# A change to a kernel

A Trainium2 kernel in raw Bass. Each change is traced through the code before it is run; then its result is given, and at the end why.

## The inputs

From the reference program:

~~~python
D_MODEL = 1024
BATCH = 1
SEQ = 512
DEPTH = 1
HG_HEADS = 4
HG_DIM = 128
HG_WIDTH = HG_HEADS * HG_DIM
CHUNK = 64
ATT_Q_HEADS = 8
ATT_KV_HEADS = 2
ATT_HEAD_DIM = 64
ATT_GROUP = ATT_Q_HEADS // ATT_KV_HEADS
ATT_WIDTH = ATT_Q_HEADS * ATT_HEAD_DIM
KV_WIDTH = ATT_KV_HEADS * ATT_HEAD_DIM
WINDOW = 128
BLOCK = 128
NUM_BUCKETS = 32
MAX_DISTANCE = 128
D_FF = 2816
N_MOD = 9
EPS = 1e-6
MIX_WIDTH = HG_WIDTH + ATT_WIDTH
IN_SPLITS = (HG_WIDTH, HG_WIDTH, HG_WIDTH, HG_WIDTH, HG_WIDTH, ATT_WIDTH, KV_WIDTH, KV_WIDTH)
D_IN = sum(IN_SPLITS)
kernel_name = "hybrid_hgrn2_swa_macaron_encoder"
_drawn_inputs = setup_inputs
def setup_inputs(seed: int = 0) -> dict:
    key = jax.random.key(seed)
    ks = jax.random.split(key, 16)
    L, D, F = DEPTH, D_MODEL, D_FF
    nrm = jax.random.normal
    return {
        "x": nrm(ks[0], (BATCH, SEQ, D), jnp.float32),
        "c": nrm(ks[1], (BATCH, D), jnp.float32),
        "w_ada": nrm(ks[2], (L, D, N_MOD * D), jnp.float32) * 0.02,
        "b_ada": nrm(ks[3], (L, N_MOD * D), jnp.float32) * 0.02,
        "norm_g": 1.0 + 0.02 * nrm(ks[4], (L, 3, D), jnp.float32),
        "w_ffn1_in": nrm(ks[5], (L, D, 2 * F), jnp.float32) * D ** -0.5,
        "w_ffn1_out": nrm(ks[6], (L, F, D), jnp.float32) * F ** -0.5,
        "w_ffn2_in": nrm(ks[7], (L, D, 2 * F), jnp.float32) * D ** -0.5,
        "w_ffn2_out": nrm(ks[8], (L, F, D), jnp.float32) * F ** -0.5,
        "w_mix_in": nrm(ks[9], (L, D, D_IN), jnp.float32) * D ** -0.5,
        "w_mix_out": nrm(ks[10], (L, MIX_WIDTH, D), jnp.float32) * MIX_WIDTH ** -0.5,
        "hgrn_lb": nrm(ks[11], (2, L + 1, HG_WIDTH), jnp.float32),
        "hgrn_norm_g": 1.0 + 0.02 * nrm(ks[12], (L, HG_WIDTH), jnp.float32),
        "qk_norm_g": 1.0 + 0.02 * nrm(ks[13], (L, 2, ATT_HEAD_DIM), jnp.float32),
        "attn_sink": 0.5 * nrm(ks[14], (L, ATT_Q_HEADS), jnp.float32),
        "rel_bias": 0.5 * nrm(ks[15], (NUM_BUCKETS, ATT_Q_HEADS), jnp.float32),
    }
def setup_inputs(seed=0):
    import zlib
    import numpy as np
    out = dict(_drawn_inputs(seed))
    spreads = {}
    factors = {'b_ada': 2.725,
     'norm_g': 7.524,
     'hgrn_lb': 4.606,
     'hgrn_norm_g': 8.0,
     'qk_norm_g': 8.0,
     'attn_sink': 8.0,
     'rel_bias': 4.103}
    for name, (base, spread) in spreads.items():
        noise = np.random.default_rng([zlib.crc32(name.encode()), seed]).standard_normal(out[name].shape)
        drawn = base * np.exp(spread * noise) if base else spread * noise
        out[name] = __import__('jax').numpy.asarray(drawn.astype(out[name].dtype))
    for name, factor in factors.items():
        out[name] = (out[name] * factor).astype(out[name].dtype)
    return out
~~~

## The kernel

This version passes the check below. Parts that the changes do not touch are left out, as marked.

~~~python
import math
from contextlib import ExitStack
import concourse.bass as bass
import numpy as np
from concourse import mybir
P = 128
TOK = 512
D = 1024
DT = D // P
TT = TOK // P
FF = 2816
FT = FF // P
FPAIRS = FT // 2
HH = 4
QH, KVH, DH = 8, 2, 64
GRP = QH // KVH
AW = QH * DH
HW_ = HH * P
D_IN = 5 * HW_ + AW + 2 * KVH * DH
WIN = 128
NB, MAXD = 32, 128
EPS = 1e-6
NEG = -1e30
ROW = 512
# ... lines 25 to 37 left out
R_QKG = 116
Z_FF, Z_FB, Z_Q, Z_AQ, Z_AK, Z_AV, Z_I, Z_G = 0, 4, 8, 12, 16, 17, 18, 22
LEVELS = 8
def bucket_table():
    table = np.zeros((NB + 1, ROW), np.float32)
    for i in range(ROW):
# ... lines 44 to 47 left out
        half = NB // 2
# ... lines 49 to 66 left out
def build(nc, x, c, w_ada, b_ada, norm_g, w_ffn1_in, w_ffn1_out, w_ffn2_in, w_ffn2_out,
# ... lines 68 to 72 left out
    AX = mybir.AxisListType
# ... lines 74 to 80 left out
    def at(name, shape, dt, offset):
        return nc.alloc_sbuf_tensor_at(name, shape, dt, offset=offset)
    def take(nbytes):
        here = top[0]
        top[0] += (nbytes + 63) // 64 * 64
        return here
    KB = 1024
# ... lines 88 to 94 left out
    O_RAW0, O_RAW1 = take(8 * KB), take(8 * KB)
# ... lines 96 to 101 left out
    ada_acc = at("ada_acc", [P, D], f32, o_ada + 16 * KB)
# ... lines 103 to 106 left out
    ident = at("ident", [P, P], f32, take(512))
    ones = at("ones", [P, P], f32, take(512))
    masks = at("masks", [P, LEVELS, P], mybir.dt.uint8, take(1024))
    vec = at("vec", [P, P], f32, take(512))
    modv = at("modv", [P, 9 * DT], f32, take(288))
    cact = at("cact", [P, DT], f32, take(32))
    fac = at("fac", [P, 3, DT], f32, take(96))
    gates = at("gates", [P, 3, DT], f32, take(96))
    eps_t = at("eps_t", [P, 1], f32, take(4))
    ind_qk = at("ind_qk", [P, 18], f32, take(72))
    lb_t = at("lb_t", [P, 8, 8], f32, take(256))
    lbv, omlb = lb_t[:, 6, :], lb_t[:, 7, :]
    sink_r = at("sink_r", [1, QH], f32, take(32))
# ... lines 120 to 125 stand in the diff
    rms0 = at("rms0", [P, 3, TT], f32, take(48))
    wbias = at("wbias", [P, 2, 2], f32, take(16))
    wb0 = at("wb0", [P, 4], f32, take(16))
    sel_b = at("sel_b", [10, 2, P], f32r, take(1024))
    region = take(0)
    region += (o_hi - region) % 2048
    x_nat = at("x_nat", [P, TT, D], f32, region + 64 * KB)
    scale_in = [at(f"scale_in{i}", [P, DT, 2 * P], f32, o) for i, o in enumerate((o_hi, o_lo + 8 * KB))]
    scale_half = [at(f"scale_half{i}", [P, 4, TOK], f32, o) for i, o in enumerate((o_hi + 8 * KB, o_ada))]
# ... lines 135 to 140 stand in the diff
    xn = at("xn", [P, TT, D], f32, region + 48 * KB)
    table = at("table", [NB + 1, ROW], f32, o_ada + 16 * KB)
    rows = at("rows", [P, P], f32, region + 82 * KB + 512)
    c_row = at("c_row", [DT, P], f32, region + 82 * KB)
    row8 = at("row8", [QH, ROW], f32, region + 80 * KB)
# ... lines 146 to 185 left out
    with ctx:
        bank = [ctx.enter_context(nc.psum_tensor(f"bank{i}", [P, TOK], f32)) for i in range(8)]
        def sem(name):
            return ctx.enter_context(nc.semaphore(name))
# ... lines 190 to 197 left out
        whi_done, wlo_done, stage_done = sem("whi_done"), sem("wlo_done"), sem("stage_done")
        consts_loaded, c_loaded, c_step = sem("consts_loaded"), sem("c_loaded"), sem("c_step")
        bias_consts = sem("bias_consts")
        rows_loaded = sem("rows_loaded")
        masks_loaded = sem("masks_loaded")
        x_loaded = [sem("x_loaded0"), sem("x_loaded1")]
# ... lines 204 to 210 stand in the diff
        first_split, first_used = sem("first_split"), sem("first_used")
        s_step, s_mm, shift_out = sem("s_step"), sem("s_mm"), sem("shift_out")
        p0_raw, wb_step, wb_sum, wb_done = (sem(n) for n in ("p0_raw", "wb_step", "wb_sum", "wb_done"))
        bias_mm, rowpad_done = sem("bias_mm"), sem("rowpad_done")
        bias_stored, rows_stored = sem("bias_stored"), sem("rows_stored")
        bias_loaded = [sem("bias_loaded0"), sem("bias_loaded1")]
        sink_step = sem("sink_step")
        lb_dve, lb_exp, qg_done = sem("lb_dve"), sem("lb_exp"), sem("qg_done")
# ... lines 219 to 221 left out
        class Norm:
            def __init__(self, r):
# ... lines 224 to 228 left out
                self.rt = sem(f"n{r}_rt")
                self.rinv, self.t = sem(f"n{r}_rinv"), sem(f"n{r}_t")
                self.hi, self.lo = sem(f"n{r}_hi"), sem(f"n{r}_lo")
                if r:
                    self.sq, self.ss = sem(f"n{r}_sq"), sem(f"n{r}_ss")
                    self.acc, self.bc = sem(f"n{r}_acc"), sem(f"n{r}_bc")
# ... lines 235 to 240 left out
        norms = [Norm(r) for r in range(3)]
        x_upd = [sem(f"x_upd{r}") for r in range(3)]
        fac_done = [sem(f"fac_done{r}") for r in range(3)]
# ... lines 244 to 304 left out
        XN_BANK = (4, 5, 6, 4, 5, 6, 4, 5)
        block = ctx.enter_context(nc.Block())
        @block.sync
        def _(sp):
            wa = w_ada[0].rearrange("(k p) m -> p k m", p=P)
            def load_scale(q, piece):
                sp.dma_start(scale_in[q][:, 4 * piece:4 * piece + 4, :],
                             wa[:, 4 * piece:4 * piece + 4, D + 2 * P * q:D + 2 * P * (q + 1)]
                             ).then_inc(first_ready[2 * q + piece], 16)
            def load_scale_half(piece):
                sp.dma_start(scale_half[piece][:], wa[:, 4 * piece:4 * piece + 4, D + TOK:2 * D]
                             ).then_inc(first_ready[4 + piece], 16)
            def load_shift(half, piece):
                sp.dma_start(shift_in[half][piece][:], wa[:, 4 * piece:4 * piece + 4, half * TOK:(half + 1) * TOK]
                             ).then_inc(first_ready[2 * half + piece], 16)
            def load_ada(v, kk):
                sp.wait_ge(acc_step, 8 * v + 2 * (kk - 1))
                sp.dma_start(ada[kk % 2][:], wa[:, 2 * kk:2 * kk + 2, bass.ds(v * D, D)]
                             ).then_inc(ada_ready[kk % 2], 16)
            def load_w(n, tiles, ready):
                dst = (w_first[n] if n < 2 else raw[n % 2])[:].rearrange("p (k m) -> p k m", k=DT)
                col = n % 2 * FF + n // 2 * 2 * P
                sp.dma_start(dst[:, tiles, :], ffns[0].w_in[:, tiles, col:col + 2 * P]).then_inc(ready, 16)
# ... lines 328 to 339 stand in the diff
            load_scale(1, 1)
            load_w(1, everything, raw_ready[1])
            load_scale_half(0)
            load_scale_half(1)
            sp.wait_ge(whi_done, 1)
            load_w(2, everything, raw_ready[0])
# ... lines 346 to 356 stand in the diff
            def load_ffn(f, with_ada):
                def load_in(i, u):
                    if f.r and isinstance(i, int) and (i, u) == (1, 0):
                        sp.wait_ge(norms[f.r].wacc, 1)
                    slot_free(f.n0 + 2 * i + u)
                    sp.dma_start(raw[u][:].rearrange("p (k m) -> p k m", k=DT),
                                 f.w_in[:, :, bass.ds(u * FF + i * (2 * P), 2 * P)]).then_inc(raw_ready[u], 16)
# ... lines 364 to 366 left out
                if with_ada:
                    sp.wait_ge(shift_out, 2)
# ... lines 369 to 404 left out
            sp.dma_start(masks[:], masks_c.ap()).then_inc(masks_loaded, 16)
            wmi = w_mix_in[0].rearrange("(k p) m -> p k m", p=P)
            wq = wmi[:, :, 5 * HW_:5 * HW_ + AW].rearrange("p k (g j d) -> p k g j d", g=KVH, j=GRP)
            for m in range(M_MIXIN):
                n = N_MIXIN + m
                if m == 2:
                    sp.wait_ge(norms[1].wacc, 1)
                slot_free(n)
                dst = raw[n % 2][:].rearrange("p (k m) -> p k m", k=DT)
                if 2 * m in (Z_AQ, Z_AQ + 2):
                    for jj in range(2):
                        for g in range(KVH):
                            col = jj * P + g * DH
                            sp.dma_start(dst[:, :, col:col + DH], wq[:, :, g, 2 * m - Z_AQ + jj, :]
                                         ).then_inc(raw_ready[n % 2], 16)
                else:
                    if 2 * m < Z_Q:
                        col = HW_ + 2 * m * P
                    elif 2 * m < Z_AQ:
                        col = (2 * m - Z_Q) * P
                    elif 2 * m == Z_AK:
                        col = 5 * HW_ + AW
                    else:
                        col = 3 * HW_ + (2 * m - Z_I) * P
# ... lines 429 to 458 left out
        def _(pool):
# ... lines 460 to 480 left out
            def norm_pool(nm):
                for q in range(1, nm.pool_adds):
                    pool.wait_ge(nm.sq, q + 1)
                    if q > 1:
                        pool.wait_ge(nm.acc, q - 1)
                    d, before = nm.order[q], nm.order[q - 1]
                    nc.gpsimd.tensor_tensor(sq[:, d, :], sq[:, d, :], sq[:, before, :], ALU.add).then_inc(nm.acc, 1)
            weight_bias(norms[1])
            norm_pool(norms[1])
            pool.wait_ge(acc_step, 72)
            nc.gpsimd.memset(a_diag[:], 0.0).then_inc(a_zero, 1)
            nc.gpsimd.memset(av[:, :, :, DH:DH + 1], 1.0).then_inc(a_zero, 1)
            pool.wait_ge(hg_prep, 16)
            nc.gpsimd.tensor_tensor(k_sum[:], zt(Z_FF, HH), zt(Z_FB, HH), ALU.add).then_inc(k_added, 1)
# ... lines 495 to 498 left out
        def _(a):
            sc = nc.scalar
            def whi(n, reg=None):
                m = n if reg is None else reg + n
                a.wait_ge(raw_ready[n % 2], raw_value(n) if reg is None else 8 * reg + raw_value(n))
                if n >= 2:
                    a.wait_ge(stage_done, m - 1)
                src = w_first[n] if reg is None and n < 2 else raw[n % 2]
                sc.activation(w_hi[n % 2][:], src[:], ACT.Copy).then_inc(whi_done, 1)
            for f in ffns:
                a.sem_inc(f.silu, 1 if f.r else 2)
            a.wait_ge(pool_set, 3)
            sc.activation(warm[:, 1:2], eps_t[:], ACT.Silu)
            a.wait_ge(pool_set, 5)
            for r0, src in ((R_BADA, b_ada.rearrange("o (r q) -> (o r) q", q=P)),
# ... lines 514 to 516 left out
                a.dma_start(rows[r0:r0 + src.shape[0], :], src).then_inc(rows_loaded, 16)
            for half in range(2):
                a.dma_start(rows[R_QKG:R_QKG + 2, half * DH:(half + 1) * DH], qk_norm_g[0]).then_inc(rows_loaded, 16)
            a.dma_start(sink_r[:], attn_sink).then_inc(bias_consts, 16)
            a.dma_start(table[:], table_c.ap()).then_inc(bias_consts, 16)
            a.dma_start(relb[0:NB, :], rel_bias).then_inc(bias_consts, 16)
            a.wait_ge(c_step, 1)
            sc.activation(cact[:], bank[2][:, 0:DT], ACT.Silu).then_inc(c_step, 1)
            sc.activation(warm[:, 2:3], eps_t[:], ACT.Sqrt)
            def square(t):
                a.wait_ge(x_loaded[t // 2], 16)
                sc.activation(xn[:, t, :], x_nat[:, t, :], ACT.Square, accum_out=rms0[:, 0, t:t + 1]).then_inc(xsq_done, 1)
            def evac_x(d):
                a.wait_ge(x_tr, d + 1)
                sc.activation(xT[:, d, :], bank[X_BANK[d]][:], ACT.Copy).then_inc(xT_act, 1)
            def first_hi(d):
                a.wait_ge(xn_tr, d + 1)
                a.wait_ge(fac_done[0], (1, 1, 2, 2, 3, 3, 3, 3)[d])
                sc.activation(h_hi[:, d, :], bank[XN_BANK[d]][:], ACT.Copy, scale=fac[:, 0, d:d + 1]
                              ).then_inc(norms[0].hi, 1)
            def first_t(d):
                a.wait_ge(norms[0].lo, d + 1)
                sc.activation(tmod[:, d, :], bank[XN_BANK[d]][:], ACT.Copy, scale=fac[:, 0, d:d + 1]
# ... lines 540 to 557 stand in the diff
            first_hi(0)
            first_hi(1)
            a.wait_ge(raw_ready[0], 16)
# ... lines 561 to 572 stand in the diff
            evac_x(3)
            evac_x(4)
            first_hi(4)
            first_hi(5)
            first_t(4)
            first_hi(6)
            first_t(5)
            first_hi(7)
# ... lines 581 to 592 left out
            for cc in range(2):
                ins = sc.activation(act[:, cc, :], bank[2 + cc][:], ACT.Copy)
            ins.then_inc(p0_raw, 1)
            whi(3)
            a.wait_ge(shift_out, 2)
            for d in range(4, DT):
                shifted_hi(d)
# ... lines 600 to 606 stand in the diff
                            bias_rows.unsqueeze(0).to_broadcast([P, QH * ROW])).then_inc(bias_stored, 16)
            def norm_square(nm, q):
                a.wait_ge(x_upd[nm.r - 1], q + 1)
                d = nm.order[q]
                sc.activation(sq[:, d, :], xT[:, d, :], ACT.Square).then_inc(nm.sq, 1)
            def norm_scaled(nm, q):
                a.wait_ge(x_upd[nm.r - 1], q + 1)
                a.wait_ge(fac_done[nm.r], 1)
                d = nm.order[q]
                sc.activation(nm.u_hi[:, d, :], xT[:, d, :], ACT.Copy, scale=fac[:, nm.r, d:d + 1]).then_inc(nm.uhi, 1)
            def load_sqrt():
                sc.activation(warm[:, 0:1], eps_t[:], ACT.Sqrt)
            def norm_root(nm):
                a.wait_ge(nm.ss, 1)
                sc.activation(rt4[:], nm.bank[:, 0:P], ACT.Sqrt, bias=eps_t[:], scale=1.0 / D).then_inc(nm.rt, 1)
            def norm_hi(nm):
                for q, d in enumerate(nm.order):
                    a.wait_ge(nm.t, q + 1)
                    if q == DT - 1:
                        sc.activation(rinv[:], nm.factor[:], ACT.Copy).then_inc(nm.rt, 1)
# ... lines 627 to 630 left out
                    sc.activation(h_hi[:, d, :], tmod[:, d, :], ACT.Identity,
                                  bias=modv[:, 3 * nm.r * DT + d:3 * nm.r * DT + d + 1]).then_inc(nm.hi, 1)
            def ffn_act(f, last):
# ... lines 634 to 637 left out
                first = 0
                if f.r:
                    nm, first = norms[f.r], 1
# ... lines 641 to 646 left out
                else:
# ... lines 648 to 655 left out
                    first = 2
# ... lines 657 to 814 left out
            def o_root(h):
                a.wait_ge(oh_ss, h + 1)
                sc.activation(rto[:, h, :], bank[h][:], ACT.Sqrt, bias=eps_t[:], scale=1.0 / P).then_inc(oh_rt, 1)
            def o_hi(h):
                a.wait_ge(oh_m, h + 1)
                sc.activation(h_hi[:, h, :], z[:, Z_Q + h, :], ACT.Copy).then_inc(mx_hi, 1)
# ... lines 821 to 839 left out
            for q, d in enumerate(FFN_ORDER):
                a.wait_ge(y_tr, q + 1)
                sc.activation(y[:, :, d * P:(d + 1) * P], bank[d][:].rearrange("p (t q) -> p t q", q=P),
                              ACT.Copy).then_inc(y_done, 1)
        @block.vector
        def _(v):
            ve = nc.vector
            def wlo(n, reg=None):
                v.wait_ge(whi_done, n + 1 if reg is None else reg + (n + 1))
                src = w_first[n] if reg is None and n < 2 else raw[n % 2]
                ve.tensor_tensor(w_lo[n % 2][:], src[:], as_f32(w_hi[n % 2][:]), ALU.subtract
                                 ).then_inc(wlo_done, 1)
            def ada_chunk(vec_no, kk, acc, chunk=None):
                if chunk is None:
                    chunk = ada[kk % 2]
                    v.wait_ge(ada_ready[kk % 2], 32 * vec_no + (16 * (kk // 2) - 48))
                for t in range(2):
                    k = 2 * kk + t
                    if k == 0:
                        ins = ve.tensor_scalar(acc, chunk[:, 0, :], cact[:, 0:1], None, ALU.mult)
                    else:
                        v.wait_ge(acc_step, 8 * vec_no + k)
                        ins = ve.scalar_tensor_tensor(acc, chunk[:, t, :], cact[:, k:k + 1], acc, ALU.mult, ALU.add)
# ... lines 863 to 873 stand in the diff
                return lb_t[:, i, :].rearrange("p (d h) -> p d h", d=2)
            def factor(r, vectors):
                v.wait_ge(ada_out, vectors)
                ve.scalar_tensor_tensor(fac[:, r, :], modv[:, (3 * r + 1) * DT:(3 * r + 2) * DT], 1.0,
                                        vec[:, R_NORMG + r * DT:R_NORMG + (r + 1) * DT], ALU.add, ALU.mult
                                        ).then_inc(fac_done[r], 1)
            def branch_gate(r):
                ve.tensor_scalar(gates[:, r, :], modv[:, (3 * r + 2) * DT:(3 * r + 3) * DT],
                                 1.0 if r == 1 else 0.5, None, ALU.mult).then_inc(fac_done[r], 1)
            def norm_add(nm, q):
                v.wait_ge(nm.sq, q + 1)
                v.wait_ge(nm.acc, q - 1)
                d, before = nm.order[q], nm.order[q - 1]
                ve.tensor_tensor(sq[:, d, :], sq[:, d, :], sq[:, before, :], ALU.add).then_inc(nm.acc, 1)
            def norm_root(nm):
                v.wait_ge(nm.rt, 1)
                ve.reciprocal(rinv4[:], rt4[:]).then_inc(nm.rinv, 1)
            def norm_t(nm, d):
                if d == nm.order[0]:
                    v.wait_ge(nm.bc, 1)
                    v.wait_ge(fac_done[nm.r], 1)
                ve.scalar_tensor_tensor(tmod[:, d, :], xT[:, d, :], fac[:, nm.r, d:d + 1], nm.factor[:],
                                        ALU.mult, ALU.mult).then_inc(nm.t, 1)
            def norm_lo(nm, q):
                v.wait_ge(nm.hi, q + 1)
                d = nm.order[q]
                ve.scalar_tensor_tensor(h_lo[:, d, :], tmod[:, d, :],
                                        modv[:, 3 * nm.r * DT + d:3 * nm.r * DT + d + 1],
                                        as_f32(h_hi[:, d, :]), ALU.add, ALU.subtract).then_inc(nm.lo, 1)
            def norm_ulo(nm, q):
                v.wait_ge(nm.uhi, q + 1)
                d = nm.order[q]
                ve.scalar_tensor_tensor(nm.u_lo[:, d, :], xT[:, d, :], fac[:, nm.r, d:d + 1],
                                        as_f32(nm.u_hi[:, d, :]), ALU.mult, ALU.subtract).then_inc(nm.ulo, 1)
# ... lines 908 to 912 left out
            def norm_evict(nm, outs):
                v.wait_ge(nm.rt, 2)
                v.wait_ge(nm.wsum, 1)
# ... lines 916 to 946 stand in the diff
                ve.tensor_tensor_reduce(out=xn[:, t, :], in0=x_nat[:, t, :], in1=x_nat[:, t, :], scale=1.0,
                                        scalar=0.0, op0=ALU.mult, op1=ALU.add, accum_out=rms0[:, 0, t:t + 1]
                                        ).then_inc(xsq_done, 1)
            def first_lo(d):
                v.wait_ge(norms[0].hi, d + 1)
                ve.scalar_tensor_tensor(h_lo[:, d, :], bank[XN_BANK[d]][:], fac[:, 0, d:d + 1], as_f32(h_hi[:, d, :]),
                                        ALU.mult, ALU.subtract).then_inc(norms[0].lo, 1)
            def shifted_lo(d):
                v.wait_ge(norms[0].hi, DT + d + 1)
                ve.scalar_tensor_tensor(h_lo[:, d, :], tmod[:, d, :], modv[:, d:d + 1], as_f32(h_hi[:, d, :]),
                                        ALU.add, ALU.subtract).then_inc(norms[0].lo, 1)
# ... lines 958 to 988 stand in the diff
            scale_step(1)
# ... lines 990 to 997 stand in the diff
                shift_step(0, k)
            first_lo(6)
            first_lo(7)
            for k in range(3, DT):
                shift_step(0, k)
# ... lines 1003 to 1015 stand in the diff
                    if k == 0:
                        ins = ve.tensor_scalar(wb_acc[:, u, :], w[:, 0, :], modv[:, 0:1], None, ALU.mult)
                    else:
                        v.wait_ge(wb_step, 8 * u + k)
                        ins = ve.scalar_tensor_tensor(wb_acc[:, u, :], w[:, k, :], modv[:, k:k + 1], wb_acc[:, u, :],
                                                      ALU.mult, ALU.add)
                    ins.then_inc(wb_step, 1)
            def first_pair(f):
                v.wait_ge(p0_raw, 3)
                for cc in range(2):
                    ve.scalar_tensor_tensor(act[:, cc, :], act[:, cc, :], wb0[:, 2 + cc:3 + cc], raw_gate[:, cc, :],
                                            ALU.add, ALU.mult)
            def ffn_dve(f, with_ada, last):
                def pair(i, vec_no=None, q=0, finish=False, last=False, early=None):
# ... lines 1030 to 1045 left out
                    if vec_no is not None:
                        ada_chunk(vec_no, 2 * q + 1, ada_acc[:])
                def alo(j, s):
                    v.wait_ge(f.ahi, j + 1)
                    ve.tensor_tensor(a_lo[s][:], act[:, bass.ds(2 * j, 2), :], as_f32(a_hi[s][:]), ALU.subtract
                                     ).then_inc(f.alo, 1)
                if with_ada:
                    wlo(f.n0 + 3)
                    shift_product(0)
                    pair(1, 2, 0, early=lambda f: shift_product(1))
                    v.wait_ge(wb_sum, 1)
                    ve.tensor_copy(wb0[:], bank[4][:, 0:4]).then_inc(wb_done, 1)
# ... lines 1058 to 1068 stand in the diff
                        pair(2 * i + 2, i + 2, 1)
                    pair(FPAIRS - 2, 6, 0, True)
                else:
# ... lines 1072 to 1077 left out
                if with_ada:
                    pair(FPAIRS - 1, 6, 1, last=True)
                    v.wait_ge(ada_out, 6)
# ... lines 1081 to 1099 left out
                v.wait_ge(fac_done[f.r], 2 if f.r else 4)
                nm = norms[1]
                for q, d in enumerate(FFN_ORDER):
# ... lines 1103 to 1106 left out
                    ve.scalar_tensor_tensor(xT[:, d, :], bank[d][:], gates[:, f.r, d:d + 1], xT[:, d, :],
                                            ALU.mult, ALU.add).then_inc(x_upd[f.r], 1)
# ... lines 1109 to 1142 left out
            def double_part(b, h0, heads, d, keys):
                n = heads * TOK // (2 * b)
                first = h0 * TOK // b
                tb = totals(d, b)[:, first:first + 2 * n].rearrange("p (n two) -> p n two", two=2)
                arr, which = (zt((Z_FF, Z_FB)[d], HH), d) if keys else (qp[d], 1 - d)
                part = halves(arr[:, h0:h0 + heads].rearrange("p h t -> p (h t)"), b)[:, :, which, :]
# ... lines 1149 to 1228 left out
            def maximum(u):
                n, j, g, h = unit(u)
                w = key_tiles(n)
                first = P if n == 0 else 0
# ... lines 1233 to 1356 left out
        def _(pe):
            te = nc.tensor
# ... lines 1359 to 1362 left out
            def stage_k8(s, banks, middle=None):
                for cc in range(2):
                    if cc and middle:
                        middle()
                    for k in range(DT):
                        col = k * 2 * P + cc * P
# ... lines 1369 to 1385 left out
            def norm_total(nm):
                pe.wait_ge(nm.acc, DT - 1)
# ... lines 1388 to 1397 left out
            def stage_u(s, banks, nm):
                for q, k in enumerate(nm.order):
                    pe.wait_ge(nm.ulo, q + 1)
                    for cc in range(2):
                        col = k * 2 * P + cc * P
# ... lines 1403 to 1412 left out
                for cc in range(2):
                    ins = te.matmul(nm.wbank[:, cc:cc + 1], nm.prod[:, 0, cc * P:(cc + 1) * P], ones[:, 0:1],
# ... lines 1415 to 1418 left out
            te.transpose(bank[2][:, 0:DT], c_row[:], ident[0:DT, 0:DT]).then_inc(c_step, 1)
            def ada_sum(vec_no, acc=ada_acc, b0=4):
                pe.wait_ge(acc_step, 8 * vec_no + 8)
                if not isinstance(vec_no, int):
# ... lines 1423 to 1429 stand in the diff
                for t in rows:
                    ins = te.transpose(dst[:, t * P:(t + 1) * P], src[:, t, d * P:(d + 1) * P], ident[:])
                return ins
            def turn_x(d):
# ... lines 1434 to 1468 stand in the diff
                s, b0 = u % 2, 2 * (u % 2)
                for k in tiles:
                    pe.wait_ge(norms[0].hi, count + k + 1)
                    for cc in range(2):
                        te.matmul(bank[b0 + cc][:], w_hi[s][:, cols(k, cc)], h_hi[:, k, :], start=(k == 0), stop=False)
            def lo_hi(u, tiles):
                s, b0 = u % 2, 2 * (u % 2)
                for k in tiles:
                    for cc in range(2):
                        ins = te.matmul(bank[b0 + cc][:], w_lo[s][:, cols(k, cc)], h_hi[:, k, :], start=False, stop=False)
                return ins
            def hi_lo(u, tiles, count=0):
                s, b0 = u % 2, 2 * (u % 2)
                for k in tiles:
                    pe.wait_ge(norms[0].lo, count + k + 1)
                    for cc in range(2):
# ... lines 1485 to 1525 stand in the diff
            pe.wait_ge(xT_act, 3)
            turn_xn(4)
            pe.wait_ge(norms[0].t, 4)
            turn_x(3)
            turn_x(4)
            pe.wait_ge(wlo_done, 2)
            lo_hi(1, range(4)).then_inc(first_used, 1)
# ... lines 1533 to 1539 stand in the diff
                    turn_xn(7)
                hi_hi(0, tiles)
                lo_hi(0, tiles)
                ins = hi_lo(0, tiles)
            ins.then_inc(stage_done, 1)
            hi_hi(1, (4, 5))
            pe.wait_ge(norms[0].t, 7)
            turn_x(5)
# ... lines 1548 to 1557 stand in the diff
                pe.wait_ge(wb_step, 16)
                pe.wait_ge(xT_act, DT)
                for i in range(4):
                    ins = te.matmul(bank[4][:, i:i + 1], wb_acc[:, i // 2, (i % 2) * P:(i % 2 + 1) * P], ones[:, 0:1],
                                    start=True, stop=True)
                ins.then_inc(wb_sum, 1)
            def first_whole(f):
                pe.wait_ge(whi_done, 3)
                pe.wait_ge(p0_raw, 1)
# ... lines 1567 to 1573 stand in the diff
                hi_lo(2, range(4, DT), DT).then_inc(stage_done, 1)
                pe.wait_ge(wlo_done, 4)
                pe.wait_ge(p0_raw, 2)
                stage_k8(1, (bank[2], bank[3]))
            def ffn_pe(f, with_ada, between):
                def pair(i, vec_no=None, middle=None):
                    pe.wait_ge(wlo_done, 2 * i + (f.n0 + 1))
                    pe.wait_ge(f.silu, i + 1)
                    stage_k8(0, (bank[0], bank[1]), middle)
                    if vec_no is not None:
                        ada_sum(vec_no)
                    up(i)
                def up(i):
                    pe.wait_ge(wlo_done, 2 * i + (f.n0 + 2))
                    pe.wait_ge(f.act, i + 1)
                    stage_k8(1, (bank[2], bank[3]))
                if f.r:
                    pe.wait_ge(wlo_done, f.n0 + 1)
                    pe.wait_ge(f.silu, 1)
                    stage_u(f.n0 % 2, (bank[0], bank[1]), norms[f.r])
                    pe.wait_ge(wlo_done, f.n0 + 2)
                    pe.wait_ge(f.act, 1)
                    stage_h((f.n0 + 1) % 2, (bank[2], bank[3]), norms[f.r])
                if with_ada:
# ... lines 1598 to 1604 left out
                    pe.wait_ge(ada_out, 6)
# ... lines 1606 to 1608 left out
                def out_stage(j, s, first=False, last=False):
                    pe.wait_ge(wlo_done, j + (f.n1 + 1))
                    pe.wait_ge(f.alo, j + 1)
                    for q, d in enumerate(FFN_ORDER):
# ... lines 1613 to 1615 left out
                        for t in range(2):
                            col = t * D + d * P
# ... lines 1618 to 1805 left out
            def values(h):
                pe.wait_ge(far_act, h + 1)
                pe.wait_ge(far_dve, h + 1)
                for t in range(TT):
                    for s in range(TT):
                        if s == t:
                            part = a_diag[:, h, t * P:(t + 1) * P]
                        elif s == t ^ 1:
                            part = at1[h][:, s, :]
                        else:
                            part = at2[h % 2][:, s, (t % 2) * P:(t % 2 + 1) * P]
# ... lines 1817 to 1837 left out
            def out_part(m, tiles, halves=range(2)):
                s = (N_MIXOUT + m) % 2
                for cc in halves:
                    for k in tiles:
                        if m == 0 and cc == 0 and k < HH:
                            pe.wait_ge(mx_lo, k + 1)
                        col = k * 2 * P + cc * P
# ... lines 1845 to 1887 left out
~~~

## The check

Each version is built for the chip and then run in the instruction-level simulator with its race detector on. The run must end, and the outputs must be finite and agree with the reference within bounds. A version can fail by a data race, a semaphore race, a deadlock, NaN or inf, wrong values, a read of memory that it has not written, or a refusal by the build. The simulator fills memory that was never written with NaN and refuses most reads of bytes that still belong to an earlier tile. The race detector takes semaphore waits and drains, with what follows from them, as order. Queue order serves between TensorE's matmuls and transposes, except in the row-tile case below; on another engine it does not order a compute instruction's write after an earlier compute instruction's read, whatever the distance. It also counts as data races, when nothing orders them, two engines on one PSUM bank and 32-partition quadrant, reads included; two matmuls from different row tiles of one tiling mode into one bank and quadrant; and two Pool instructions in which different Q7 cores both read or both write the same 16 partitions, the cores being counted from each operand's start partition. A wait on an engine's compute instruction covers its earlier compute instructions. Most reads of SBUF or PSUM bytes last written under another tensor's name are refused, padding included.

## Change 1, to the kernel above

~~~diff
--- before.py
+++ after.py
@@ -120,6 +120,7 @@
     sink_b = at("sink_b", [P, QH], f32, take(32))
     neg_sink = at("neg_sink", [P, QH], f32, take(32))
     qg8 = at("qg8", [P, 1], f32, take(4))
+    ada_col = at("ada_col", [P, DT], f32, take(32))
     relb = at("relb", [NB + 1, QH], f32, take(32))
     st = at("softmax_stats", [P, 5, 32], f32, take(640))
     warm = at("warm", [P, 3], f32, take(12))
@@ -135,6 +136,7 @@
     shift_in = [[at(f"shift_in{h}{i}", [P, 4, TOK], f32, o) for i, o in enumerate(pair)] for h, pair in enumerate(
         ((o_ada + 8 * KB, region + 4 * KB), (o_ada, region + 48 * KB)))]
     scale_acc = at("scale_acc", [P, TOK], f32, O_RAW1)
+    quarter_acc = [at(f"quarter_acc{q}", [P, 2 * P], f32, O_RAW1 + (2 + q) * KB) for q in range(2)]
     raw_gate = at("raw_gate", [P, 2, TOK], f32, region + 56 * KB)
     w_first = [at(f"w_first{u}", [P, 2048], f32, region + (32 + 8 * u) * KB) for u in range(2)]
     wb_acc = at("wb_acc", [P, 2, 2 * P], f32, region + 12 * KB)
@@ -204,7 +206,7 @@
         pool_set = sem("pool_set")
         ada_ready = [sem("ada_ready0"), sem("ada_ready1")]
         first_ready = [sem(f"ada_first_ready{i}") for i in range(7)]
-        acc_step, ada_mm, ada_out = sem("acc_step"), sem("ada_mm"), sem("ada_out")
+        acc_step, ada_mm, ada_red, ada_out = sem("acc_step"), sem("ada_mm"), sem("ada_red"), sem("ada_out")
         vec_step = sem("vec_step")
         x_tr, xT_act = sem("x_tr"), sem("xT_act")
         xsq_done, xn_done, xn_tr = (sem(n) for n in ("xsq_done", "xn_done", "xn_tr"))
@@ -328,12 +330,12 @@
             everything = slice(0, DT)
             sp.dma_start(c_row[:], c.rearrange("o (t q) -> (o t) q", q=P)).then_inc(c_loaded, 16)
             sp.dma_start(ident[:], ident_c.ap()).then_inc(consts_loaded, 16)
+            load_scale(0, 0)
+            load_scale(0, 1)
             for half in range(2):
                 sp.dma_start(x_nat[:, 2 * half:2 * half + 2, :],
                              x[0].rearrange("(t p) d -> p t d", p=P)[:, 2 * half:2 * half + 2, :]
                              ).then_inc(x_loaded[half], 16)
-            load_scale(0, 0)
-            load_scale(0, 1)
             load_w(0, slice(0, 4), first_ready[6])
             load_w(0, slice(4, DT), raw_ready[0])
             load_scale(1, 0)
@@ -346,11 +348,10 @@
             sp.wait_ge(s_mm, 1)
             load_shift(0, 0)
             load_shift(0, 1)
-            sp.wait_ge(s_step, 8)
+            sp.wait_ge(s_mm, 4)
             load_shift(1, 0)
             sp.wait_ge(xn_tr, DT)
             load_shift(1, 1)
-            sp.wait_ge(s_mm, 3)
             load_w(3, everything, raw_ready[1])
             def slot_free(n):
                 sp.wait_ge(wlo_done, n - 1)
@@ -540,18 +541,16 @@
                               ).then_inc(norms[0].t, 1)
             def shifted_hi(d):
                 sc.activation(h_hi[:, d, :], tmod[:, d, :], ACT.Identity, bias=modv[:, d:d + 1]).then_inc(norms[0].hi, 1)
-            square(0)
             a.wait_ge(vec_step, 1)
             sc.activation(vec[:], bank[0][:, 0:P], ACT.Copy).then_inc(vec_step, 1)
+            square(0)
             square(2)
             a.wait_ge(xsq_done, TT)
             sc.activation(rms0[:, 1, :], rms0[:, 0, :], ACT.Sqrt, bias=eps_t[:], scale=1.0 / D).then_inc(norms[0].rt, 1)
             a.wait_ge(norms[0].rinv, 1)
-            sc.activation(xn[:, 0, :], x_nat[:, 0, :], ACT.Copy, scale=rms0[:, 2, 0:1]).then_inc(xn_done, 1)
+            sc.activation(xn[:, 0, :], x_nat[:, 0, :], ACT.Copy, scale=rms0[:, 2, 0:1]).then_inc(norms[0].rt, 1)
             a.wait_ge(sink_step, 1)
-            sc.activation(sink_b[:], bank[6][:, 0:QH], ACT.Copy).then_inc(sink_step, 1)
-            a.wait_ge(bias_mm, 1)
-            sc.activation(row8[:], bank[0][0:QH, :], ACT.Copy).then_inc(rowpad_done, 1)
+            sc.activation(sink_b[:], bank[0][:, 0:QH], ACT.Copy).then_inc(sink_step, 1)
             evac_x(0)
             a.wait_ge(first_ready[6], 16)
             sc.activation(w_hi[0][:, 0:4 * 2 * P], w_first[0][:, 0:4 * 2 * P], ACT.Copy).then_inc(first_split, 1)
@@ -561,12 +560,14 @@
             sc.activation(w_hi[0][:, 4 * 2 * P:], w_first[0][:, 4 * 2 * P:], ACT.Copy).then_inc(whi_done, 1)
             first_t(0)
             first_t(1)
+            a.wait_ge(bias_mm, 1)
+            sc.activation(row8[:], bank[3][0:QH, :], ACT.Copy).then_inc(rowpad_done, 1)
+            whi(1)
+            first_hi(2)
+            first_hi(3)
             evac_x(1)
             a.wait_ge(rowpad_done, 1)
             a.dma_start(bias_rows.rearrange("(h j) -> h j", h=QH), row8[:]).then_inc(rows_stored, 16)
-            first_hi(2)
-            first_hi(3)
-            whi(1)
             evac_x(2)
             first_t(2)
             first_t(3)
@@ -600,7 +601,7 @@
             for d in range(5, DT):
                 evac_x(d)
             def late_start():
-                a.wait_ge(lb_dve, 4)
+                a.wait_ge(lb_dve, 5)
                 sc.activation(lb_t[:, 3:5, :], lb_t[:, 1:3, :], ACT.Exp).then_inc(lb_exp, 1)
                 a.wait_ge(rows_stored, 16)
                 a.dma_start(shear.rearrange("(p e) -> p e", p=P)[:, 0:QH * ROW],
@@ -863,11 +864,16 @@
                     ins.then_inc(acc_step, 1)
             def ada_finish(vec_no, j, b0=4):
                 v.wait_ge(ada_mm, vec_no + 1)
-                ve.tensor_tensor(modv[:, bass.ds(j * DT, DT)], bank[b0][:, 0:DT], vec[:, bass.ds(j * DT, DT)], ALU.add
+                for half in range(2):
+                    ve.tensor_reduce(ada_col[:, 4 * half:4 * half + 4], bank[b0 + half][:].rearrange("p (t q) -> p t q", q=P),
+                                     AX.X, ALU.add).then_inc(ada_red, 1)
+                v.wait_ge(ada_red, 2 * vec_no + 2)
+                ve.tensor_tensor(modv[:, bass.ds(j * DT, DT)], ada_col[:], vec[:, bass.ds(j * DT, DT)], ALU.add
                                  ).then_inc(ada_out, 1)
             for f in ffns:
                 v.sem_inc(f.act, 1 if f.r else 2)
             v.sem_inc(acc_step, 16)
+            v.sem_inc(ada_red, 4)
             v.sem_inc(ada_out, 2)
             l0 = vec[:, R_LB:R_LB + 16].rearrange("p (d l h) -> p l d h", d=2, l=2)
             def dh(i):
@@ -916,31 +922,34 @@
                 ve.tensor_copy(wbias[:, nm.r - 1, :], nm.wbank[:, 0:2]).then_inc(nm.ev, 1)
                 for cc in range(2):
                     ve.tensor_tensor(outs[cc], bank[cc][:], rinv[:], ALU.mult).then_inc(nm.ev, 1)
-            def first_step(j, out, chunks, k):
-                chunk = chunks[k // 4][:, k % 4, :]
-                if k == 0:
-                    ins = ve.tensor_scalar(out, chunk, cact[:, 0:1], None, ALU.mult)
+            def first_step(step, out, chunk, k, first=0):
+                if k == first:
+                    ins = ve.tensor_scalar(out, chunk, cact[:, k:k + 1], None, ALU.mult)
                 else:
-                    v.wait_ge(s_step, 8 * j + k)
+                    v.wait_ge(s_step, step + k - first)
                     ins = ve.scalar_tensor_tensor(out, chunk, cact[:, k:k + 1], out, ALU.mult, ALU.add)
                 ins.then_inc(s_step, 1)
+            def quarter_step(q, k):
+                if k % 4 == 0:
+                    v.wait_ge(first_ready[2 * q + k // 4], 16)
+                first_step((0, 8)[q], quarter_acc[q][:], scale_in[q][:, k, :], k, (0, 4)[q])
             def scale_step(k):
                 if k % 4 == 0:
                     v.wait_ge(first_ready[4 + k // 4], 16)
-                first_step(0, scale_acc[:], scale_half, k)
+                first_step(12, scale_acc[:], scale_half[k // 4][:, k % 4, :], k)
             def shift_step(half, k):
                 if k % 4 == 0:
                     v.wait_ge(first_ready[2 * half + k // 4], 32)
-                first_step(1 + half, ada_acc[:, half * TOK:(half + 1) * TOK], shift_in[half], k)
+                first_step((20, 28)[half], ada_acc[:, half * TOK:(half + 1) * TOK], shift_in[half][k // 4][:, k % 4, :], k)
             def first_factor(tiles, sums):
                 for d, src in zip(tiles, sums):
                     ins = ve.scalar_tensor_tensor(fac[:, 0, d:d + 1], src, modv[:, DT + d:DT + d + 1],
                                                   vec[:, R_NORMG + d:R_NORMG + d + 1], ALU.add, ALU.mult)
                 ins.then_inc(fac_done[0], 1)
             def shift_finish(half):
-                v.wait_ge(s_mm, 4 + half)
+                v.wait_ge(s_mm, 5 + half)
                 tiles = slice(4 * half, 4 * half + 4)
-                ve.tensor_tensor(modv[:, tiles], bank[7][:, 8 + 4 * half:12 + 4 * half], vec[:, tiles], ALU.add
+                ve.tensor_tensor(modv[:, tiles], bank[7][:, 10 + 4 * half:14 + 4 * half], vec[:, tiles], ALU.add
                                  ).then_inc(shift_out, 1)
             def square(t):
                 v.wait_ge(x_loaded[t // 2], 16)
@@ -958,31 +967,36 @@
             def split_first(tiles):
                 ve.tensor_tensor(w_lo[0][:, tiles], w_first[0][:, tiles], as_f32(w_hi[0][:, tiles]), ALU.subtract
                                  ).then_inc(wlo_done if tiles.start else first_split, 1)
+            v.wait_ge(c_step, 2)
+            for k in range(DT):
+                quarter_step(0, k)
             square(1)
-            square(3)
             v.wait_ge(vec_step, 2)
             ve.tensor_scalar(modv[:, DT:2 * DT], vec[:, DT:2 * DT], 1.0, None, ALU.add).then_inc(lb_dve, 1)
+            v.wait_ge(lb_dve, 1)
+            v.wait_ge(s_mm, 1)
+            first_factor((0, 1), (bank[7][:, 0:1], bank[7][:, 1:2]))
+            square(3)
             v.wait_ge(norms[0].rt, 1)
             ve.reciprocal(rms0[:, 2, :], rms0[:, 1, :]).then_inc(norms[0].rinv, 1)
             v.wait_ge(norms[0].rinv, 1)
             for t in range(1, TT):
                 ve.tensor_scalar(xn[:, t, :], x_nat[:, t, :], rms0[:, 2, t:t + 1], None, ALU.mult).then_inc(xn_done, 1)
-            v.wait_ge(lb_dve, 1)
-            v.wait_ge(s_mm, 1)
-            first_factor((0, 1), (bank[7][:, 0:1], bank[3][:, 0:1]))
             v.wait_ge(first_split, 1)
             split_first(slice(0, 4 * 2 * P))
             first_lo(0)
             first_lo(1)
             v.wait_ge(whi_done, 1)
             split_first(slice(4 * 2 * P, 2048))
-            ve.tensor_tensor(dh(0), l0[:, 0], l0[:, 1], ALU.max).then_inc(lb_dve, 1)
+            quarter_step(1, 4)
+            quarter_step(1, 5)
+            v.wait_ge(s_mm, 2)
+            ve.tensor_tensor(modv[:, DT + 2:DT + 4], modv[:, DT + 2:DT + 4], bank[7][:, 2:4], ALU.add).then_inc(lb_dve, 1)
+            quarter_step(1, 6)
+            quarter_step(1, 7)
             v.wait_ge(lb_dve, 2)
-            ve.tensor_tensor(dh(1), l0[:, 0], dh(0), ALU.subtract).then_inc(lb_dve, 1)
-            ve.tensor_tensor(dh(2), l0[:, 1], dh(0), ALU.subtract).then_inc(lb_dve, 1)
-            ve.tensor_scalar(qg8[:], vec[:, R_QKG:R_QKG + 1], DH ** -0.5, None, ALU.mult).then_inc(qg_done, 1)
-            v.wait_ge(s_mm, 2)
-            first_factor((2, 3), (bank[7][:, 2:3], bank[3][:, 2:3]))
+            v.wait_ge(s_mm, 3)
+            first_factor((2, 3), (bank[7][:, 4:5], bank[7][:, 5:6]))
             first_lo(2)
             first_lo(3)
             scale_step(0)
@@ -990,8 +1004,8 @@
             wlo(1)
             for k in range(2, DT):
                 scale_step(k)
-            v.wait_ge(s_mm, 3)
-            first_factor(range(4, DT), [bank[7][:, d:d + 1] for d in range(4, DT)])
+            v.wait_ge(s_mm, 4)
+            first_factor(range(4, DT), [bank[7][:, d + 2:d + 3] for d in range(4, DT)])
             first_lo(4)
             first_lo(5)
             for k in range(3):
@@ -1003,13 +1017,17 @@
             shift_step(1, 0)
             shift_finish(0)
             wlo(2)
-            for k in range(1, 4):
+            for k in range(1, DT):
                 shift_step(1, k)
-            for d in range(4):
+            shifted_lo(0)
+            shift_finish(1)
+            for d in range(1, DT):
                 shifted_lo(d)
-            shift_finish(1)
-            for d in range(4, DT):
-                shifted_lo(d)
+            ve.tensor_tensor(dh(0), l0[:, 0], l0[:, 1], ALU.max).then_inc(lb_dve, 1)
+            v.wait_ge(lb_dve, 3)
+            ve.tensor_tensor(dh(1), l0[:, 0], dh(0), ALU.subtract).then_inc(lb_dve, 1)
+            ve.tensor_tensor(dh(2), l0[:, 1], dh(0), ALU.subtract).then_inc(lb_dve, 1)
+            ve.tensor_scalar(qg8[:], vec[:, R_QKG:R_QKG + 1], DH ** -0.5, None, ALU.mult).then_inc(qg_done, 1)
             def shift_product(u):
                 w = w_first[u][:].rearrange("p (k m) -> p k m", k=DT)
                 for k in range(DT):
@@ -1058,11 +1076,11 @@
                     pair(2, 2, 1, early=first_pair)
                     v.wait_ge(lb_exp, 1)
                     ve.tensor_tensor(lb_t[:, 5, :], lb_t[:, 3, :], lb_t[:, 4, :], ALU.add).then_inc(lb_dve, 1)
-                    v.wait_ge(lb_dve, 5)
+                    v.wait_ge(lb_dve, 6)
                     ve.reciprocal(lb_t[:, 0, :], lb_t[:, 5, :]).then_inc(lb_dve, 1)
-                    v.wait_ge(lb_dve, 6)
+                    v.wait_ge(lb_dve, 7)
                     ve.tensor_tensor(lbv, lb_t[:, 3, :], lb_t[:, 0, :], ALU.mult).then_inc(lb_dve, 1)
-                    v.wait_ge(lb_dve, 7)
+                    v.wait_ge(lb_dve, 8)
                     ve.tensor_scalar(omlb, lbv, -1.0, 1.0, ALU.mult, ALU.add).then_inc(lb_dve, 1)
                     with v.Fori(1, (FPAIRS - 3) // 2) as i:
                         pair(2 * i + 1, i + 2, 0, True)
@@ -1423,7 +1441,8 @@
                     pe.wait_ge(xT_act, DT)
                 pe.wait_ge(ada_out, vec_no)
                 for t in range(DT):
-                    ins = te.matmul(bank[b0][:, t:t + 1], acc[:, t * P:(t + 1) * P], ones[:, 0:1], start=True, stop=True)
+                    ins = te.transpose(bank[b0 + t // 4][:, t % 4 * P:(t % 4 + 1) * P],
+                                       acc[:, t * P:(t + 1) * P], ident[:])
                 ins.then_inc(ada_mm, 1)
             pe.sem_inc(ada_mm, 2)
             def turn(dst, src, d, rows=range(TT)):
@@ -1434,35 +1453,41 @@
                 turn(bank[X_BANK[d]], x_nat, d).then_inc(x_tr, 1)
             def turn_xn(d):
                 turn(bank[XN_BANK[d]], xn, d).then_inc(xn_tr, 1)
-            def scale_quarter(q, piece):
-                pe.wait_ge(first_ready[2 * q + piece], 16)
-                for k in range(4 * piece, 4 * piece + 4):
-                    for i in range(2):
-                        ins = te.matmul(bank[(7, 3)[i]][:, 2 * q:2 * q + 1], scale_in[q][:, k, i * P:(i + 1) * P],
-                                        cact[:, k:k + 1], start=(k == 0), stop=(k == DT - 1))
-                if piece:
-                    ins.then_inc(s_mm, 1)
+            def column_sums(step, acc, col, n=4):
+                pe.wait_ge(s_step, step)
+                for i in range(n):
+                    ins = te.matmul(bank[7][:, col + i:col + i + 1], acc[:, i * P:(i + 1) * P], ones[:, 0:1],
+                                    start=True, stop=True)
+                ins.then_inc(s_mm, 1)
+            def half_quarter():
+                pe.wait_ge(first_ready[2], 16)
+                for i in range(2):
+                    for k in range(4):
+                        ins = te.matmul(bank[7][:, 2 + i:3 + i], scale_in[1][:, k, i * P:(i + 1) * P],
+                                        cact[:, k:k + 1], start=(k == 0), stop=(k == 3))
+                ins.then_inc(s_mm, 1)
+            pe.wait_ge(rows_loaded, 16 * 6)
+            te.transpose(bank[0][:, 0:P], rows[:], ident[:]).then_inc(vec_step, 1)
+            pe.wait_ge(pool_set, 7)
+            column_sums(8, quarter_acc[0], 0, 2)
             pe.wait_ge(x_loaded[0], 16)
             turn(bank[1], x_nat, 0, (0, 1))
             pe.wait_ge(c_step, 2)
             turn(bank[2], x_nat, 1, (0, 1))
-            pe.wait_ge(rows_loaded, 16 * 6)
-            te.transpose(bank[0][:, 0:P], rows[:], ident[:]).then_inc(vec_step, 1)
+            pe.wait_ge(bias_consts, 48)
+            pe.wait_ge(vec_step, 2)
+            te.matmul(bank[3][0:QH, :], relb[:], table[:], start=True, stop=True).then_inc(bias_mm, 1)
+            te.matmul(bank[0][:, 0:QH], ones[0:1, :], sink_r[:], start=True, stop=True).then_inc(sink_step, 1)
             pe.wait_ge(x_loaded[1], 16)
             turn(bank[1], x_nat, 0, (2, 3)).then_inc(x_tr, 1)
             turn(bank[2], x_nat, 1, (2, 3)).then_inc(x_tr, 1)
-            scale_quarter(0, 0)
-            pe.wait_ge(pool_set, 7)
-            pe.wait_ge(bias_consts, 48)
-            pe.wait_ge(vec_step, 2)
-            te.matmul(bank[0][0:QH, :], relb[:], table[:], start=True, stop=True).then_inc(bias_mm, 1)
-            te.matmul(bank[6][:, 0:QH], ones[0:1, :], sink_r[:], start=True, stop=True).then_inc(sink_step, 1)
-            scale_quarter(0, 1)
-            pe.wait_ge(xn_done, TT)
-            turn_xn(0)
-            turn_xn(1)
-            pe.wait_ge(sink_step, 2)
-            turn_xn(2)
+            pe.wait_ge(norms[0].rt, 2)
+            for rows_done, part in ((1, (0, 1)), (2, (2,)), (3, (3,))):
+                pe.wait_ge(xn_done, rows_done)
+                for d in range(3):
+                    ins = turn(bank[XN_BANK[d]], xn, d, part)
+                    if rows_done == 3:
+                        ins.then_inc(xn_tr, 1)
             def cols(k, cc):
                 return slice(k * 2 * P + cc * P, k * 2 * P + (cc + 1) * P)
             def hi_hi(u, tiles, count=0):
@@ -1485,41 +1510,27 @@
                         ins = te.matmul(bank[b0 + cc][:], w_hi[s][:, cols(k, cc)], h_lo[:, k, :],
                                         start=False, stop=(k == DT - 1))
                 return ins
-            def column_sums(step, acc, col):
-                pe.wait_ge(s_step, step)
-                for i in range(4):
-                    ins = te.matmul(bank[7][:, col + i:col + i + 1], acc[:, i * P:(i + 1) * P], ones[:, 0:1],
-                                    start=True, stop=True)
-                ins.then_inc(s_mm, 1)
-            def second_shift_sums():
-                pe.wait_ge(s_step, 20)
-                pe.wait_ge(first_ready[3], 32)
-                for i in range(4):
-                    te.matmul(bank[7][:, 12 + i:13 + i], ada_acc[:, TOK + i * P:TOK + (i + 1) * P], ones[:, 0:1],
-                              start=True, stop=False)
-                    for k in range(4, DT):
-                        ins = te.matmul(bank[7][:, 12 + i:13 + i], shift_in[1][1][:, k - 4, i * P:(i + 1) * P],
-                                        cact[:, k:k + 1], start=False, stop=(k == DT - 1))
-                ins.then_inc(s_mm, 1)
-            pe.wait_ge(rowpad_done, 1)
+            pe.wait_ge(sink_step, 2)
             pe.wait_ge(xT_act, 1)
             pe.wait_ge(first_split, 1)
             hi_hi(0, (0, 1))
+            pe.wait_ge(fac_done[0], 1)
+            half_quarter()
             pe.wait_ge(first_split, 2)
             lo_hi(0, (0, 1))
             hi_lo(0, (0, 1))
             pe.wait_ge(norms[0].t, 1)
             turn_xn(3)
-            pe.wait_ge(fac_done[0], 1)
-            scale_quarter(1, 0)
+            pe.wait_ge(lb_dve, 2)
+            column_sums(12, quarter_acc[1], 4, 2)
             pe.wait_ge(norms[0].t, 2)
             turn_x(2)
-            scale_quarter(1, 1)
+            pe.wait_ge(wlo_done, 1)
             hi_hi(0, (2, 3))
             lo_hi(0, (2, 3))
             hi_lo(0, (2, 3))
             pe.wait_ge(xT_act, 2)
-            pe.wait_ge(fac_done[0], 2)
+            pe.wait_ge(rowpad_done, 1)
             pe.wait_ge(whi_done, 2)
             hi_hi(1, range(4))
             hi_lo(1, range(4))
@@ -1533,7 +1544,7 @@
             pe.wait_ge(xT_act, 5)
             turn_xn(5)
             turn_xn(6)
-            column_sums(8, scale_acc, 4)
+            column_sums(20, scale_acc, 6)
             for tiles in ((4, 5), (6, 7)):
                 if tiles[0] == 6:
                     pe.wait_ge(norms[0].t, 5)
@@ -1548,10 +1559,10 @@
             turn_x(6)
             lo_hi(1, (4, 5))
             hi_lo(1, (4, 5))
+            column_sums(28, ada_acc, 10)
             pe.wait_ge(norms[0].t, 8)
             turn_x(7)
             hi_hi(1, (6, 7))
-            column_sums(16, ada_acc, 8)
             lo_hi(1, (6, 7))
             hi_lo(1, (6, 7)).then_inc(stage_done, 1)
             def shift_sums():
@@ -1567,7 +1578,7 @@
                 hi_hi(2, range(4), DT)
                 pe.wait_ge(wlo_done, 3)
                 lo_hi(2, range(4))
-                second_shift_sums()
+                column_sums(36, ada_acc[:, TOK:2 * TOK], 14)
                 hi_lo(2, range(4), DT)
                 hi_hi(2, range(4, DT), DT)
                 lo_hi(2, range(4, DT))
~~~

### Trace

1. Hunks in order.
   - `ada_col` added: 32 B, rounded to 64 by `take`.
   - `quarter_acc[q]`: 1 KiB each, at O_RAW1+2 KB and +3 KB.
   - New semaphore `ada_red`.
   - SP: scale loads ahead of x; `load_shift(1,0)` waits `s_mm` 4; `load_w(3)` loses its `s_mm` 3 wait.
   - ACT: vec copy first; xn row 0 increments `norms[0].rt`; sink in bank 0; bias rows in bank 3; `whi(1)` and row8 reordered; `lb_dve` 5.
   - DVE: `ada_finish` reduces two banks; step bases and bank 7 columns renumbered; quarter steps; lb work moved late.
   - PE: `ada_sum` by transposes; `column_sums`, `half_quarter`; xn turned by rows; waits changed.

2. Space. The takes from `ident` on add up to 5888 B before and 5952 B after. `region` is rounded relative to `o_hi` by 2048; from a 2 KiB-aligned base both end at 6144, so the tensors above do not move. The lines before `ident` are partly left out.

3. `s_step` arithmetic. Quarter 0: k=0 does not wait, k=1 waits 1, k=7 waits 7, ending at 8. Quarter 1: `first=4`, k=4 is the `tensor_scalar`, k=5 waits 9, k=7 waits 11, ending at 12. Scale: base 12, ending at 20. Shift halves end at 28 and 36. PE waits 8, 12, 20, 28, 36. All agree.

4. `s_mm` and columns. 1: cols 0,1; 2: `half_quarter` cols 2,3; 3: cols 4,5; 4: cols 6-9, read as `d + 2`; 5: cols 10-13; 6: cols 14-17. `shift_finish` waits 5 and 6 and reads `10+4*half`. In the half quarter PE sums k 0-3 and DVE adds k 4-7; `modv[DT+2:DT+4]` holds 1+vec plus the PE part. The factor then uses the whole sum. Values agree.

5. Does PE write bank 7 while DVE reads it? `half_quarter` follows `fac_done[0]` 1, which closes the read of cols 0,1. `column_sums(12)` follows `lb_dve` 2, the add that reads 2:4. The sum at 20 needs scale steps, issued after `first_factor((2, 3))`; a wait on an engine's compute instruction covers its earlier compute ones. The sum at 28 follows the factor of 4-7 likewise, and 36 follows `shift_finish(0)`. In `half_quarter` i is the outer loop, so col 2's group ends before col 3's `start` clears the bank's bits; the Trainium skill's PSUM page says bits, not data, are cleared. Closed.

6. Banks 0 and 3. The sink matmul writes bank 0 after `vec_step` 2 (the vec copy done); `hi_hi(0)` on banks 0 and 1 waits `sink_step` 2 and `xT_act` 1. Bias rows go to bank 3; `hi_hi(1)` on banks 2 and 3 waits `xT_act` 2 and `rowpad_done` 1. `ones` and `relb` are read after `pool_set` 7 and `bias_consts` 48. No collision there.

7. xn rows. ACT makes row 0 and raises `rt` to 2; DVE makes rows 1-3, `xn_done` 1, 2, 3. PE waits `rt` 2, then turns (0,1) at 1, (2) at 2, (3) at 3. Only the row 3 pass increments `xn_tr`, once per d, so `first_hi(0)` sees a full bank. DVE waits only `rt` 1, and the second increment follows `rinv`. The counts hold.

8. Deadlock at the start? PE: c transpose, rows transpose (`vec_step` 1), then `s_step` 8. DVE needs `c_step` 2 from ACT, which ACT gives before waiting on `vec_step`. DVE then waits `vec_step` 2 and `s_mm` 1 before `square(3)`; ACT waits `xsq_done` 4 only after the vec copy. It moves on.

9. Middle. ACT's `first_hi(2)` needs `fac_done` 2, so `s_mm` 3, so PE past t 1 and `lb_dve` 2. t 1 is `first_t(0)`, before it on ACT. `lb_dve` 2 needs `s_mm` 2, after `hi_hi(0,(0,1))`, fed by `first_hi(0)` and `first_hi(1)`. `wlo_done` 1 is DVE's second split, already issued. `evac_x(1)` follows `first_hi(3)`, needing `xn_tr` 4 from `turn_xn(3)`, before PE's wait for `xT_act` 2. No cycle.

10. Late part. DVE `shift_step(1,4)` waits `first_ready[3]` 32, loaded after `xn_tr` 8; `turn_xn(7)` needs t 5, hence `first_lo(4)`, issued earlier. `column_sums(36)` on PE needs hi 9-12 and `wlo_done` 3, both reachable; DVE's `shifted_lo(0)` needs hi 9, after `shift_out` 1. `shift_finish(1)` then gets `s_mm` 6. Open to the end.

11. Buffers overlaid. `scale_half[1]` and `shift_in[1][0]` share o_ada: `s_mm` 4 follows `s_step` 20, so the reads are over. `scale_acc` is 2 KB and `quarter_acc` starts at +2 KB, inside the raw 1 bytes; `load_w(3)` comes after the `s_mm` 4 wait on the same SP stream, which covers all three. `shift_in[1][1]` is loaded over xn after `xn_tr` 8, and its DVE reads end before `s_mm` 6 and `shift_out` 2. DVE writes ada_acc again only past `s_mm` 6. `first_ready` waits for 16 are met before the second load of each: `s_mm` 1 follows both of quarter 0's, `s_mm` 4 both of quarter 1's. Where w_hi, h_hi and h_lo lie is left out, but scale_in[0]'s reads end before `s_mm` 1, which `fac_done` 1 and `rinv` follow, and scale_in[1]'s end before `first_lo(4)`.

12. lb chain. 1 modv, 2 add, 3 dh(0), 4 and 5 dh(1), dh(2), then 6, 7, 8. Waits 3, 5, 6, 7, 8 match. DVE reaches dh(0) after `shifted_lo(7)`, whose `shifted_hi(7)` ACT issues before any call of `late_start`. Fine.

13. ada path. `ada_red` starts at 4; vector 2 makes 6 = 2·2+2, vector 5 makes 12. Transposes put tile t at bank b0+t//4, 128 columns each; the reduce over the inner q gives the sum over input partitions, 4 columns per bank. Is `ada_col` rewritten under a read? `ada_mm` for the next vector follows PE's `ada_out` wait, the completion of the add that read it; that also guards banks 4 and 5. Operands are fp32 PSUM to SBUF, one PSUM input each. Before the first use PE has waited t 8 and `xT_act` 8, so bank 5 is free. Calls for vectors 6 to 8, perhaps with another b0, are left out; whether b0+1 is idle there is not shown.

14. Weighing. No printed line gives a fault. The riskiest new access is `ada_sum` on bank b0+1, closed for vector 2 by t 8 and `xT_act` 8 and for vectors 3 to 5 by `pe.wait_ge(ada_out, vec_no)`; bank 7 reuse is closed by `fac_done[0]`, `lb_dve` and the `s_step` waits. The forecast is that it passes, the unseen calls of vectors 6 to 8 being the remaining risk of a bank conflict.

Verdict before the run: it passes the check (chance of passing: 77 in 100).

### Result

The version passed the check. It also gave the right result on a Trainium2 chip.

## Why change 1 passed

A near version failed with a data race:

~~~text
PsumBankConflict: PSUM bank conflict (core 0): PE WRITE(bank7) and the earlier DVE READ(bank7) both use PSUM bank 7, partitions 0-31, and nothing orders them: the earlier instruction is DVE instruction #28 and engine PE is only synchronized with DVE instructions through #27.
Prior Instruction I-1462 : DVE TensorTensor wait:S[s_mm]>=2 out=[dt.float32@modv_69_set+10:[[72, 128], [1, 2]]] in=[dt.float32@modv_69_set+10:[[72, 128], [1, 2]], dt.float32@bank7_set+2:[[512, 128], [1, 2]]] op=AluOpType.add  update:S[lb_dve]++1
[cut]
~~~

From that version to this one:

~~~diff
--- before.py
+++ after.py
@@ -989,8 +989,10 @@
             v.wait_ge(whi_done, 1)
             split_first(slice(4 * 2 * P, 2048))
-            for k in range(4, DT):
-                quarter_step(1, k)
+            quarter_step(1, 4)
+            quarter_step(1, 5)
             v.wait_ge(s_mm, 2)
             ve.tensor_tensor(modv[:, DT + 2:DT + 4], modv[:, DT + 2:DT + 4], bank[7][:, 2:4], ALU.add).then_inc(lb_dve, 1)
+            quarter_step(1, 6)
+            quarter_step(1, 7)
             v.wait_ge(lb_dve, 2)
             v.wait_ge(s_mm, 3)
@@ -1520,4 +1522,5 @@
             pe.wait_ge(norms[0].t, 1)
             turn_xn(3)
+            pe.wait_ge(lb_dve, 2)
             column_sums(12, quarter_acc[1], 4, 2)
             pe.wait_ge(norms[0].t, 2)
~~~

The weakest place is bank 7. DVE reads it in `ve.tensor_tensor(modv[:, DT + 2:DT + 4], ..., bank[7][:, 2:4], ALU.add)`, and PE soon writes columns 4 and 5 of the same bank. Disjoint columns do not help. The Trainium skill's PSUM page counts conflicts per bank and 32-partition quadrant, and so does the stated check.

In the near version all four `quarter_step(1, k)` stood before the add. `column_sums(12, quarter_acc[1], 4, 2)` waits only for `s_step` 12, raised by the last of them, so that wait stopped one DVE instruction short of the add. The message fits this. It names the add (`wait:S[s_mm]>=2`, `bank7_set+2`, `S[lb_dve]++1`) as DVE #28, with PE synchronized through #27. The PE instruction is cut off, so `column_sums(12, ...)` is the likely writer.

This version adds `pe.wait_ge(lb_dve, 2)`, which only the add's own increment can satisfy. It also moves steps 6 and 7 behind the add. By the stated rule that a wait on an engine's compute instruction covers its earlier compute instructions, `s_step` 12 now covers the add too. Either edit alone should therefore suffice; neither was run alone.

The new wait closes no cycle. The add needs `s_mm` 2, which `half_quarter()` raises earlier on PE.

The trace in hindsight. Step 5 decided it: it asked whether PE writes bank 7 under a DVE read and closed the add's read with "`column_sums(12)` follows `lb_dve` 2", the line the near version lacked. It did not note that the moved steps 6 and 7 give a second cover through `s_step` 12. Step 13 left vectors 6 to 8 and their bank b0+1 open because their calls are not printed; the pass settles that for the check, and the chip run gave the right result. Step 11 left the places of `w_hi`, `h_hi` and `h_lo` open in the same way.

To carry over. When partial sums are combined by a DVE read of a PSUM bank that PE writes again in other columns, check that PE's next wait names the reading instruction or a later DVE one, not the step just before it.
